# Retuning of the FFN down-projection schedule: per-column-block unit orders and generator lags around the transposed-activation forms

A Trainium2 kernel in Tile, reviewed for correctness before it was run.

## The reference

~~~python
import math
import jax, jax.numpy as jnp
from jax import lax
import numpy as np
D_MODEL = 2048
BATCH = 1
SEQ = 256
DEPTH = 1
CHUNK = 64
Q_BLOCK = 128
ATT_HEADS = 4
ATT_HEAD_DIM = 128
ATT_V_DIM = 2 * ATT_HEAD_DIM
ATT_WIDTH = ATT_HEADS * ATT_V_DIM
ROPE_THETA = 10000.0
CONV_CH = D_MODEL - ATT_WIDTH
CONV_WIDTH = 31
QK_COLS = ATT_HEADS * 2 * ATT_HEAD_DIM
IN_COLS = 2 * QK_COLS + ATT_WIDTH + 2 * CONV_CH
MIX_WIDTH = ATT_WIDTH + CONV_CH
FFN_HIDDEN = int(math.ceil(8 * D_MODEL / 3 / 256) * 256)
EPS = 1e-6
LN_EPS = 1e-5
kernel_name = "hybrid_diffattn_conformerconv_block"
def rms_norm(x, g, eps=EPS):
    xf = x.astype(jnp.float32)
    y = xf * lax.rsqrt(jnp.mean(xf * xf, axis=-1, keepdims=True) + eps)
    return (y * g.astype(jnp.float32)).astype(x.dtype)
def layer_norm(x, g, b, eps=LN_EPS):
    xf = x.astype(jnp.float32)
    mu = jnp.mean(xf, axis=-1, keepdims=True)
    var = jnp.mean(jnp.square(xf - mu), axis=-1, keepdims=True)
    y = (xf - mu) * lax.rsqrt(var + eps)
    return (y * g.astype(jnp.float32) + b.astype(jnp.float32)).astype(x.dtype)
def rope_tables(seq, dim):
    inv_freq = ROPE_THETA ** (-jnp.arange(0, dim, 2, dtype=jnp.float32) / dim)
    ang = jnp.arange(seq, dtype=jnp.float32)[:, None] * inv_freq[None, :]
    ang = jnp.concatenate([ang, ang], axis=-1)
    return jnp.cos(ang), jnp.sin(ang)
def apply_rope(t, cos, sin):
    half = t.shape[-1] // 2
    t1, t2 = t[..., :half], t[..., half:]
    rot = jnp.concatenate([-t2, t1], axis=-1)
    c = cos[None, :, None, None, :].astype(t.dtype)
    s = sin[None, :, None, None, :].astype(t.dtype)
    return t * c + rot * s
def diff_attention(q, k, v, lam):
    B, S, H, _, d = q.shape
    E = v.shape[-1]
    nb = S // Q_BLOCK
    scale = 1.0 / math.sqrt(d)
    qb = q.reshape(B, nb, Q_BLOCK, H, 2, d).transpose(1, 0, 2, 3, 4, 5)
    key_chunk = jnp.arange(S) // CHUNK
    def one_block(args):
        q_blk, i = args
        q_chunk = (i * Q_BLOCK + jnp.arange(Q_BLOCK)) // CHUNK
        s = jnp.einsum('bqhcd,bkhcd->bhcqk', q_blk, k).astype(jnp.float32) * scale
        mask = key_chunk[None, :] <= q_chunk[:, None]
        s = jnp.where(mask[None, None, None], s, -jnp.inf)
        p = jax.nn.softmax(s, axis=-1)
        w = p[:, :, 0] - lam * p[:, :, 1]
        return jnp.einsum('bhqk,bkhe->bqhe', w.astype(v.dtype), v)
    out = lax.map(one_block, (qb, jnp.arange(nb)))
    return out.transpose(1, 0, 2, 3, 4).reshape(B, S, H, E)
def causal_depthwise_conv(u, w, b):
    y = lax.conv_general_dilated(
        u, w.astype(u.dtype), window_strides=(1,), padding=[(CONV_WIDTH - 1, 0)],
        dimension_numbers=('NWC', 'WIO', 'NWC'), feature_group_count=u.shape[-1])
    return y + b.astype(u.dtype)
def setup_inputs(seed: int = 0) -> dict:
    key = jax.random.key(seed)
    ks = jax.random.split(key, 20)
    f32 = jnp.float32
    L = DEPTH
    d = ATT_HEAD_DIM
    nrm = lambda k, shape, s: jax.random.normal(k, shape, f32) * s
    return {
        "x": jax.random.normal(ks[0], (BATCH, SEQ, D_MODEL), f32),
        "norm1_g": 1.0 + nrm(ks[1], (L, D_MODEL), 0.02),
        "w_in": nrm(ks[2], (L, D_MODEL, IN_COLS), D_MODEL ** -0.5),
        "q_norm_g": 1.0 + nrm(ks[3], (L, d), 0.02),
        "k_norm_g": 1.0 + nrm(ks[4], (L, d), 0.02),
        "lambda_q1": nrm(ks[5], (L, d), 0.1),
        "lambda_k1": nrm(ks[6], (L, d), 0.1),
        "lambda_q2": nrm(ks[7], (L, d), 0.1),
        "lambda_k2": nrm(ks[8], (L, d), 0.1),
        "subln_g": 1.0 + nrm(ks[9], (L, ATT_V_DIM), 0.02),
        "conv_w": nrm(ks[10], (L, CONV_WIDTH, 1, CONV_CH), CONV_WIDTH ** -0.5),
        "conv_b": nrm(ks[11], (L, CONV_CH), 0.02),
        "conv_ln_g": 1.0 + nrm(ks[12], (L, CONV_CH), 0.02),
        "conv_ln_b": nrm(ks[13], (L, CONV_CH), 0.02),
        "w_out": nrm(ks[14], (L, MIX_WIDTH, D_MODEL), MIX_WIDTH ** -0.5),
        "norm2_g": 1.0 + nrm(ks[15], (L, D_MODEL), 0.02),
        "w_gate": nrm(ks[16], (L, D_MODEL, FFN_HIDDEN), D_MODEL ** -0.5),
        "w_up": nrm(ks[17], (L, D_MODEL, FFN_HIDDEN), D_MODEL ** -0.5),
        "w_down": nrm(ks[18], (L, FFN_HIDDEN, D_MODEL), FFN_HIDDEN ** -0.5),
    }
def reference(x, norm1_g, w_in, q_norm_g, k_norm_g, lambda_q1, lambda_k1,
              lambda_q2, lambda_k2, subln_g, conv_w, conv_b, conv_ln_g,
              conv_ln_b, w_out, norm2_g, w_gate, w_up, w_down):
    B, S, D = x.shape
    H, d = ATT_HEADS, ATT_HEAD_DIM
    cos, sin = rope_tables(S, d)
    h = x
    for l in range(DEPTH):
        lambda_init = 0.8 - 0.6 * math.exp(-0.3 * l)
        xn = rms_norm(h, norm1_g[l])
        proj = jnp.einsum('bsd,dn->bsn', xn, w_in[l].astype(xn.dtype))
        q, k, v, ga, gg = jnp.split(
            proj, np.cumsum([QK_COLS, QK_COLS, ATT_WIDTH, CONV_CH]).tolist(), axis=-1)
        q = q.reshape(B, S, H, 2, d)
        k = k.reshape(B, S, H, 2, d)
        v = v.reshape(B, S, H, ATT_V_DIM)
        q = apply_rope(rms_norm(q, q_norm_g[l]), cos, sin)
        k = apply_rope(rms_norm(k, k_norm_g[l]), cos, sin)
        lam = (jnp.exp(jnp.sum(lambda_q1[l].astype(jnp.float32) * lambda_k1[l].astype(jnp.float32)))
               - jnp.exp(jnp.sum(lambda_q2[l].astype(jnp.float32) * lambda_k2[l].astype(jnp.float32)))
               + lambda_init)
        att = diff_attention(q, k, v, lam)
        att = rms_norm(att, subln_g[l]) * (1.0 - lambda_init)
        att = att.reshape(B, S, ATT_WIDTH)
        u = ga * jax.nn.sigmoid(gg)
        u = causal_depthwise_conv(u, conv_w[l], conv_b[l])
        u = jax.nn.silu(layer_norm(u, conv_ln_g[l], conv_ln_b[l]))
        mixed = jnp.concatenate([att, u], axis=-1)
        h = h + jnp.einsum('bsm,md->bsd', mixed, w_out[l].astype(mixed.dtype))
        hn = rms_norm(h, norm2_g[l])
        a = jnp.einsum('bsd,df->bsf', hn, w_gate[l].astype(hn.dtype))
        bu = jnp.einsum('bsd,df->bsf', hn, w_up[l].astype(hn.dtype))
        h = h + jnp.einsum('bsf,fd->bsd', jax.nn.silu(a) * bu, w_down[l].astype(hn.dtype))
    return h
_drawn_inputs = setup_inputs
def setup_inputs(seed=0):
    import zlib
    import numpy as np
    out = dict(_drawn_inputs(seed))
    spreads = {}
    factors = {'norm1_g': 2.857,
     'q_norm_g': 5.88,
     'k_norm_g': 5.66,
     'lambda_k2': 3.823,
     'subln_g': 5.333,
     'conv_b': 3.369,
     'conv_ln_g': 6.362,
     'conv_ln_b': 7.004,
     'norm2_g': 4.373}
    for name, (base, spread) in spreads.items():
        noise = np.random.default_rng([zlib.crc32(name.encode()), seed]).standard_normal(out[name].shape)
        drawn = base * np.exp(spread * noise) if base else spread * noise
        out[name] = __import__('jax').numpy.asarray(drawn.astype(out[name].dtype))
    for name, factor in factors.items():
        out[name] = (out[name] * factor).astype(out[name].dtype)
    return out
~~~

## The kernel before

This version passed the check below.

Parts that the change does not touch are left out, as marked.

~~~python
import bisect
import math
from collections import deque
from contextlib import ExitStack
import numpy as np
import concourse.bass as bass
import concourse.tile as tile
from concourse import mybir
from concourse.masks import make_identity
from concourse._compat import with_exitstack
F32 = mybir.dt.float32
F32R = mybir.dt.float32r
AF = mybir.ActivationFunctionType
ALU = mybir.AluOpType
AX = mybir.AxisListType
P = 128
D = 2048
S = 256
NM = S // P
CHUNK = 64
H = 4
DH = 128
E = 2 * DH
CC = 1024
NCT = CC // P
W = 31
FF = 5632
KD = D // P
N = 512
LINE = 128
EPS = 1e-6
LN_EPS = 1e-5
LAMBDA_INIT = 0.8 - 0.6 * math.exp(0.0)
THETA = 10000.0
MASKED = -3.0e38
ROWS = (("norm1_g", "g1", KD), ("norm2_g", "g2", KD), ("subln_g", "sg", 2),
        ("conv_b", "cb", NCT), ("conv_ln_g", "lg", NCT), ("conv_ln_b", "lb", NCT))
VECS = ("q_norm_g", "k_norm_g", "lambda_q1", "lambda_k1", "lambda_q2", "lambda_k2")
NR = sum(n for _, _, n in ROWS)
AT = {key: sum(n for _, _, n in ROWS[:i]) for i, (_, key, _) in enumerate(ROWS)}
NK = 2
WARM = (14, 5)
XPARTS = (range(0, 2), range(2, 4), range(4, 8), range(8, 12), range(12, 16))
CONV_BLOCKS = (1, 1, 2, 2, 2)
AHEAD = 2
RAW_BUFS = 4
AUX = 4
LAG = (3, 2, 6)
HL_BUFS = 4
KTILE_US = 1.30
TAP_US = 0.396
CHAIN_US = 0.127
LO_US = 0.568
FGROUPS = (4, 4, 3)
HK = KD // 2
NS = 4
REST = [k for k in range(KD) if k % HK >= NS]
TWOS = [tuple(REST[i : i + 2]) for i in range(0, len(REST), 2)]
ORDER = "sgGsgGsUUsUu"
FIRST = "gugusgsUsGsU"
Q1, Q6, Q7, Q5, Q2, Q4, Q3, QX = range(8)
PRODUCTS = ((Q6, 5, 1), (Q7, 6, 2), (Q5, 4, 3), (Q1, 0, 5), (Q2, 1, 6), (Q4, 2, 0), (Q3, 3, 4))
DOWN = (dict(pairs=((1, 0), (1, 1), (2, 0)), order="gsGgsGgsuUuUu"),
        dict(pairs=((4, 0), (4, 1), (5, 0)), order="gsGgsGgsuUuUu"),
        dict(pairs=((8, 0), (8, 1), (9, 0)), order="gsGsgsuUu"))
LOAD_AHEAD, DMA_AHEAD, SUMS_AHEAD, HI_AHEAD, LO_AHEAD = 9, 5, 5, 4, 3
BLOCKS = 2 * KD + 1
TO_TRANSPOSE = 5
def rope_constants():
    inv = np.float32(THETA) ** (-np.arange(0, DH, 2, dtype=np.float32) / np.float32(DH))
    ang = np.arange(S, dtype=np.float32)[:, None] * inv[None, :].astype(np.float32)
    c, s = np.cos(ang), np.sin(ang)
    return np.ascontiguousarray(
        np.stack([np.concatenate([c, c], -1), np.concatenate([-s, s], -1)], 1).astype(np.float32)
    )
@with_exitstack
def tile_block(
    ctx: ExitStack,
    tc: tile.TileContext,
    x, conv_w, gains, vecs, rope, wts, out, placed_at,
):
    nc = tc.nc
    PSUM = bass.MemoryType.PSUM
    act, dve, pool, pe, sp = nc.scalar, nc.vector, nc.gpsimd, nc.tensor, nc.sync
    const = ctx.enter_context(tc.tile_pool(name="const", bufs=1))
    wp = ctx.enter_context(tc.tile_pool(name="wp", bufs=4))
    early = ctx.enter_context(tc.tile_pool(name="early", bufs=2))
    prestack = ExitStack()
    pre = prestack.enter_context(tc.tile_pool(name="pre", bufs=2))
    once = prestack.enter_context(tc.tile_pool(name="once", bufs=1))
    small = prestack.enter_context(tc.tile_pool(name="small", bufs=4))
    acc_ps = ctx.enter_context(tc.tile_pool(name="acc", bufs=4, space=PSUM))
    aux_ps = ctx.enter_context(tc.tile_pool(name="aux", bufs=AUX, space=PSUM))
    h = [pre.tile([P, D], F32, tag=f"h{m}", name=f"h{m}", bufs=1) for m in range(NM)]
    rstd2 = [const.tile([P, 1], F32, tag=f"rstd2_{m}", name=f"rstd2_{m}") for m in range(NM)]
    ident = const.tile([P, P], F32, tag="ident", name="ident")
    make_identity(nc, ident)
    arena = [const.tile([P, BLOCKS, P], F32R, tag=f"l{x}", name=f"l{x}") for x in ("hi", "lo")]
    neghalf = once.tile([P, 8], F32, tag="neghalf", name="neghalf")
    pool.memset(neghalf, -0.5)
    def warm_up(n):
        warm = aux_ps.tile([P, N], F32, tag="aux", name="ps_warm")
# ... lines 103 to 105 left out
    rows = pre.tile([NR, P], F32, tag="rows", name="rows", bufs=1)
    act.dma_start(out=rows, in_=gains)
    act.copy(small.tile([P, 8], F32, tag="rsq", name="first"), neghalf)
    cols = once.tile([P, NR], F32, tag="cols", name="cols")
    def gain_columns():
        ps = aux_ps.tile([P, N], F32, tag="aux", name="ps_cols")
        pe.transpose(ps[:, :NR], rows, ident[:NR, :NR])
        act.copy(cols, ps[:, :NR])
    def col(key, k):
        return cols[:, AT[key] + k : AT[key] + k + 1]
    cw = pre.tile([P, LINE * 2], F32, tag="cw", name="cw", bufs=1)[:, : NCT * W].rearrange("p (c w) -> p c w", c=NCT)
    gcs = {}
    neg_lam = once.tile([P, 1], F32, tag="neg_lam", name="neg_lam")
    cw_rows = [pre.tile([W, N], F32, tag="va", name="cw_rows") for _ in range(CC // N)]
    rt = pre.tile([P, NM, 2, DH], F32, tag="vb", name="rt")
    gb = pre.tile([P, 2, DH], F32, tag="att", name="gb", bufs=4)
    lamv = pre.tile([P, 4, DH], F32, tag="vc", name="lamv")
# ... lines 123 to 129 left out
    def late_constants():
        late_loads()
        yield from lag(4)
        pw = aux_ps.tile([P, N], F32, tag="aux", name="ps_cw")
        for ct in range(NCT):
            pe.transpose(pw[:, ct * W : (ct + 1) * W], cw_rows[ct * P // N][:, ct * P % N : ct * P % N + P], ident[:W, :W])
        act.copy(cw.rearrange("p c w -> p (c w)"), pw[:, : NCT * W])
        while not normed:
            yield
        yield from lag(16)
        act.mul(cols[:, AT["sg"] : AT["sg"] + 2], cols[:, AT["sg"] : AT["sg"] + 2], 1.0 - LAMBDA_INIT)
        act.mul(gb[:, 0, :], gb[:, 0, :], 1.0 / math.sqrt(DH))
        hd = DH // 2
        for i, key in enumerate("qk"):
            for m in range(NM):
                t = pre.tile([P, 2, DH], F32, tag=f"gcs{key}{m}", name=f"gcs{key}{m}", bufs=1)
# ... lines 146 to 149 left out
        lp = pre.tile([P, 2, DH], F32, tag="att", name="lp", bufs=4)
        for i in range(2):
            pool.tensor_tensor(lp[:, i, :], lamv[:, 2 * i, :], lamv[:, 2 * i + 1, :], ALU.mult)
        yield from lag(4)
        dve.tensor_reduce(ls, lp, AX.X, ALU.add)
    ls = once.tile([P, 2], F32, tag="ls", name="ls")
    def negative_lambda():
        le = once.tile([P, 2], F32, tag="le", name="le")
# ... lines 158 to 160 left out
    def rsqrt_mean(dst, ss, n, eps):
        k = dst.shape[-1]
        t = small.tile([P, 8], F32, tag="rsq", name="rsq")
# ... lines 164 to 167 left out
    def lhs_pair(pfx, k):
        if k % 2 == 0:
            halves[pfx] = lhs_two(pfx, k)
        return tuple(t[:, k % 2, :] for t in halves[pfx])
    def lhs_two(pfx, k):
        at = slot[0] % (KD // 2) * 4
        slot[0] += 1
        return arena_two(at)
    def arena_two(at):
        return tuple(a[:, at : at + 4].rearrange("p (k m) c -> p k (m c)", k=2) for a in arena)
    def split_scaled(pair, src, scale):
        hi, lo = pair
# ... lines 180 to 184 left out
    def resume():
        for g in list(running):
            if next(g, StopIteration) is StopIteration:
                running.remove(g)
    def lag(n):
        for _ in range(n):
            yield
# ... lines 192 to 205 left out
    def side_step():
        two = side[:2]
        turn[0] += 1
        q = two[turn[0] % len(two)]
        spend(TAP_US if len(two) > 1 else TAP_US + CHAIN_US)
        q.popleft()()
        if not q:
            side.remove(q)
    chunks = []
    before = {}
    def block(w, cols, ks, xs, done=None, bkey=None, first=True, last=True, spare=False, cuts=()):
        ks = list(ks)
        cols = [(cols, N)] if isinstance(cols, int) else cols
        width = sum(n for _, n in cols)
        bkey = bkey if bkey is not None else ("b", len(chunks))
        i = 0
        cuts = list(cuts)
        while i < len(ks):
            part = ks[i : i + (cuts.pop(0) if cuts else NK * N // width)]
            i += len(part)
            chunks.append(dict(w=w, k0=part[0], nk=len(part), cols=cols, width=width, xs=xs, bkey=bkey,
                               first=part[0] == ks[0] and first, last=last and i == len(ks),
                               done=done if i == len(ks) else None, spare=spare, by_dma=False,
                               load=load_chunk, round=round_chunk,
                               split=split_chunk, multiply=multiply))
    next_weight = [0]
    def weights(parts):
        n = sum(w for _, _, _, w in parts)
        src = wts[next_weight[0] : next_weight[0] + P * n].rearrange("(p n) -> p n", n=n)
        placed_at.append((next_weight[0], n, parts))
        next_weight[0] += P * n
        return src
    def load_chunk(c):
        view = lambda t: t.rearrange("p (k n) -> p k n", n=c["width"])[:, : c["nk"]]
        c["view"] = view
        if c.get("spare_raw"):
            c["raw"] = view(early.tile([P, 4 * N], F32, tag="wb", name="raw")[:, : NK * N])
        else:
            c["raw"] = view(wp.tile([P, NK * N], F32, tag="raw", name="raw", bufs=RAW_BUFS))
        ks = c["ks"] if "ks" in c else range(c["k0"], c["k0"] + c["nk"])
        c["src"] = src = weights([(c["w"], k, col, n) for k in ks for col, n in c["cols"]])
        sp.dma_start(out=c["raw"].rearrange("p k n -> p (k n)"), in_=src)
    def round_chunk(c):
        c["hi"] = c["view"](wp.tile([P, NK * N], F32R, tag="whi", name="whi", bufs=HL_BUFS))
        act.copy(c["hi"], c["raw"])
        if c["by_dma"]:
            c["lo"] = c["view"](wp.tile([P, NK * N], F32R, tag="wlo", name="wlo", bufs=HL_BUFS))
            act.activation(c["lo"], c["raw"], AF.Copy, scale=-1.0)
            pool.dma_start(out=c["lo"].rearrange("p k n -> p (k n)"), in_=c["src"].bitcast(F32R), accum_op=ALU.add)
    def split_chunk(c):
        if not c["by_dma"]:
            c["lo"] = c["view"](wp.tile([P, NK * N], F32R, tag="wlo", name="wlo", bufs=HL_BUFS))
            dve.tensor_tensor(c["lo"], c["raw"], c["hi"].bitcast(F32), ALU.subtract)
            spend(LO_US * c["nk"] * c["width"] / N)
    def operand(xs, k):
        while (pair := xs(k)) is None:
            while side:
                side_step()
            resume()
        return pair
    accs = {}
    def multiply(c):
        hi, lo = c["hi"], c["lo"]
        key = c["bkey"]
        if c["first"]:
            if c["spare"]:
# ... lines 272 to 274 left out
                accs[key] = [aux_ps.tile([P, N], F32, tag="aux", name="acc") for _ in range(NM)]
            else:
                accs[key] = [acc_ps.tile([P, N], F32, tag="acc", name="acc") for _ in range(NM)]
# ... lines 278 to 289 left out
        if c is chunks[-1]:
            for m in range(NM):
                for half in (first_half, second_half):
                    for j in range(nk):
                        half(m, j)
        else:
            for j in range(nk):
                for m in range(NM):
# ... lines 298 to 309 left out
    def earlier(at, i, n):
        k = bisect.bisect_left(at, i) - n
        return at[k] if k >= 0 else None
    def may_load(i):
        c = chunks[i]
        if "kind" not in c:
            return False
        if "sides" in c:
            o = earlier(pair_at, i, 2)
            return "hi" in forms and (o is None or o in parted)
        o = earlier(two_at, i, RAW_BUFS)
        return o is None or o in parted or (o in rounded and chunks[o]["by_dma"])
    def load_until(n, forced=False):
        while loaded[0] < min(n, len(chunks)):
            i = loaded[0]
            if not (forced or may_load(i)):
                return
            loaded[0] += 1
            if i in before:
                before[i]()
            chunks[i]["load"](chunks[i])
    def may_sum(i):
        o = earlier(pair_at, i, 1)
        return "sides" not in chunks[i] or (loaded[0] > i and (o is None or o in parted))
    def sums_of(i):
        c = chunks[i]
        if "sides" in c and "t" not in c:
            load_until(i + 1, True)
            o = earlier(pair_at, i, 1)
            if o is not None:
                part_of(o)
            pair_sums(c)
# ... lines 342 to 352 left out
    def run_chunks():
        n = len(chunks)
        pair_at.extend(i for i, c in enumerate(chunks) if "sides" in c)
        two_at.extend(i for i, c in enumerate(chunks) if "kind" in c and "sides" not in c)
        at = dict(part=0, dma=0, sums=0, round=0)
        first = next(i for i, c in enumerate(chunks) if "kind" in c)
        def until(what, do, stop, only=lambda c: True, may=lambda i: True):
            while at[what] < min(n, stop) and may(at[what]):
# ... lines 361 to 363 left out
        for t in range(n):
            if t >= first - AHEAD:
# ... lines 366 to 369 left out
                load_until(t + 1 + LOAD_AHEAD)
            else:
                until("part", part_of, t + 1 + (1 if t < len(XPARTS) else AHEAD))
            part_of(t)
            chunks[t]["multiply"](chunks[t])
# ... lines 375 to 379 left out
    rstd1 = [once.tile([P, 1], F32, tag=f"rstd1_{m}", name=f"rstd1_{m}") for m in range(NM)]
    ss1 = [small.tile([P, D // N], F32, tag=f"ss1_{m}", name=f"ss1_{m}", bufs=1) for m in range(NM)]
    def square_sum(src, accum, **kw):
        junk = pre.tile([P, N], F32, tag="junk", name="junk", bufs=1)
# ... lines 384 to 388 left out
    def x_part(ks):
        for k in ks:
            ps = aux_ps.tile([P, N], F32, tag="aux", name="ps_x")
# ... lines 392 to 395 left out
    def x_rest():
# ... lines 397 to 405 left out
        for m in range(NM):
            ss = small.tile([P, 1], F32, tag="ss1", name="ss1")
# ... lines 408 to 412 left out
    NB = N // P
    HN = N // 2
    UP = NB * (S + W - 1)
    upad = [pre.tile([P, -(-UP // LINE) * LINE], F32, tag=f"upad{b}", name=f"upad{b}", bufs=1)[:, :UP].rearrange(
# ... lines 417 to 419 left out
    y = pre.tile([P, NCT, S], F32, tag="y", name="y", bufs=1)
    def glu_done(c0, nct, ps):
# ... lines 422 to 426 left out
        for m in range(NM):
            sig.append(pre.tile([P, HN], F32, tag="p1", name="sig"))
            act.activation(sig[m][:, :w], ps[m][:, :w], AF.Sigmoid, scale=rstd1[m])
        yield from lag(2)
        us = []
        for m in range(NM):
            u = pre.tile([P, HN], F32, tag="wt", name="u", bufs=4)
            dve.scalar_tensor_tensor(u[:, :w], ps[m][:, w:], rstd1[m], sig[m][:, :w], ALU.mult, ALU.mult)
            us.append(u)
        spend(0.25)
        yield from lag(3)
        yield from room(1)
        pt = aux_ps.tile([P, 2, S], F32, tag="aux", name="ps_u")
# ... lines 440 to 459 left out
    stats = [small.tile([P, 2, dve.BN_STATS_DIM], F32, tag=f"stats{m}", name=f"stats{m}", bufs=1) for m in range(NM)]
    mixc = {}
    mixa = {}
    def conv_back(b):
        pts = []
        yield from lag(3)
        yield from room(2, 2)
        for m in range(NM):
            pt = aux_ps.tile([P, N], F32, tag="aux", name="ps_y")
# ... lines 469 to 476 left out
        held[0] -= 2
        yield from lag(2)
        for m in range(NM):
            dve.bn_stats(stats[m][:, b, :], ytok[m, b])
        spend(0.3)
        if b == 0:
            return
        yield
        act.activation(small.tile([P, 8], F32, tag="rsq", name="first"), neghalf, AF.Silu)
        mv = small.tile([P, NM, 2], F32, tag="mv", name="mv")
        for m in range(NM):
            dve.bn_aggr(mv[:, m, :], stats[m].rearrange("p a b -> p (a b)"))
        lnr = small.tile([P, NM], F32, tag="lnr", name="lnr")
        rsqrt_mean(lnr, mv[:, :, 1], 1.0, LN_EPS)
        lnb = small.tile([P, NM], F32, tag="lnb", name="lnb")
        pool.tensor_tensor(lnb, mv[:, :, 0], lnr, ALU.mult)
        pool.tensor_scalar(lnb, lnb, -1.0, 0.0, ALU.mult, ALU.add)
        yield from lag(2)
        for b in range(2):
            for m in range(NM):
                act.activation(ytok[m, b], ytok[m, b], AF.Identity, bias=lnb[:, m : m + 1], scale=lnr[:, m : m + 1])
            yield
        for b in range(2):
            for t in range(NB // 2):
                yield from room(1)
                pt = aux_ps.tile([P, 2, S], F32, tag="aux", name="ps_ln")
# ... lines 503 to 506 left out
                for j in range(2):
                    ct = b * NB + 2 * t + j
                    z = pre.tile([P, S], F32, tag="p1", name="z")
                    act.activation(z, pt[:, j, :], AF.Silu, bias=col("lb", ct), scale=col("lg", ct))
                    hi = pre.tile([P, S], F32R, tag="mchi", name=f"mchi{ct}", bufs=NCT)
                    lo = pre.tile([P, S], F32R, tag="mclo", name=f"mclo{ct}", bufs=NCT)
# ... lines 513 to 517 left out
    v_sb = [pre.tile([P, H * E], F32, tag=f"v{m}", name=f"v{m}", bufs=1) for m in range(NM)]
    qkT = {key: pre.tile([P, 2 * H, S], F32, tag=f"{key}T", name=f"{key}T", bufs=1) for key in "qk"}
    def qk_done(key, b, ps):
# ... lines 521 to 524 left out
        if key == "q":
# ... lines 526 to 529 left out
            for hd in (2 * b, 2 * b + 1):
                start(attend_scores(hd))
                yield from lag(4)
    placed = set()
    def qk_rows(key, b, m, ps):
        G = N // DH
        spend(1.65)
        ss = small.tile([P, G], F32, tag="ssq", name="ssq")
        for j in range(G):
            square_sum(ps[:, j * DH : (j + 1) * DH], ss[:, j : j + 1], scale=rstd1[m])
        f = small.tile([P, G], F32, tag="fq", name="fq")
        rsqrt_mean(f, ss, DH, EPS)
        pool.tensor_scalar(f, f, rstd1[m], 0.0, ALU.mult, ALU.add)
        yield from lag(LAG[0])
        qn = pre.tile([P, G, DH], F32, tag="va", name="qn")
        for j in range(G):
            act.activation(qn[:, j, :], ps[:, j * DH : (j + 1) * DH], AF.Copy, scale=f[:, j : j + 1])
        yield from lag(LAG[1])
        t1 = pre.tile([P, G, DH], F32, tag="vb", name="t1")
        t2 = pre.tile([P, G, DH], F32, tag="vc", name="t2")
# ... lines 550 to 555 left out
        dve.tensor_tensor(t1, t1, t2, ALU.add)
        yield from lag(LAG[2])
        yield from room(1)
        pt = aux_ps.tile([P, G, P], F32, tag="aux", name="ps_qk")
# ... lines 560 to 564 left out
    def attend_scores(hd):
# ... lines 566 to 568 left out
        for m in range(NM):
            L = (m + 1) * P
            sc = aux_ps.tile([P, 2, S], F32, tag="aux", name="ps_s")
# ... lines 572 to 575 left out
            scs.append(sc)
        yield from lag(2)
        nmxs, prs, sms = [], [], []
        for m in range(NM):
            L = (m + 1) * P
            sc = scs[m]
            dve.memset(sc[:CHUNK, :, L - CHUNK : L], MASKED)
            nmx = small.tile([P, 2], F32, tag="nmx", name="nmx")
            dve.tensor_reduce(nmx, sc[:, :, :L], AX.X, ALU.max, negate=True)
            nmxs.append(nmx)
        spend(0.1)
        yield from lag(3)
        for m in range(NM):
            L = (m + 1) * P
            pr = pre.tile([P, 2, S], F32, tag="pr", name="pr", bufs=4)
            sm = small.tile([P, 2], F32, tag="sm", name="sm")
# ... lines 592 to 596 left out
        held[0] -= 2
        yield from lag(2)
        rs, a1s = [], []
        for m in range(NM):
            r = small.tile([P, 2], F32, tag="r", name="r")
            dve.reciprocal(r, sms[m])
            a1 = small.tile([P, 1], F32, tag="a1", name="a1")
# ... lines 604 to 606 left out
        spend(0.3)
        yield from lag(2)
        p1s = []
        for m in range(NM):
            L = (m + 1) * P
            p1 = pre.tile([P, S], F32, tag="p1", name="p1")
            act.activation(p1[:, :L], prs[m][:, 1, :L], AF.Copy, scale=a1s[m])
            p1s.append(p1)
        yield from lag(2)
        wts = []
        for m in range(NM):
            L = (m + 1) * P
            wt = pre.tile([P, S], F32, tag="wt", name="wt", bufs=4)
            dve.scalar_tensor_tensor(wt[:, :L], prs[m][:, 0, :L], rs[m][:, 0:1], p1s[m][:, :L], ALU.mult, ALU.add)
            wts.append(wt)
        spend(0.4)
        yield from lag(4)
        yield from room(1)
        pt = aux_ps.tile([P, 3, P], F32, tag="aux", name="ps_wt")
# ... lines 626 to 639 left out
    def attend_values(hd):
# ... lines 641 to 645 left out
        o = aux_ps.tile([P, NM, E], F32, tag="aux", name="ps_o")
        for m in range(NM):
            for k in range(m + 1):
                pe.matmul(o[:, m, :], wT[:, (0 if m == 0 else 1 + k), :], v_sb[k][:, hd * E : (hd + 1) * E],
                          start=k == 0, stop=k == m)
        yield
        ss = small.tile([P, NM], F32, tag="sso", name="sso")
        for m in range(NM):
            square_sum(o[:, m, :], ss[:, m : m + 1])
        r = small.tile([P, NM], F32, tag="ro", name="ro")
        rsqrt_mean(r, ss, E, EPS)
        yield from lag(2)
        for m in range(NM):
            at_ = pre.tile([P, E], F32, tag="att", name="att", bufs=4)
# ... lines 660 to 664 left out
        pt = aux_ps.tile([P, 2, S], F32, tag="aux", name="ps_at")
# ... lines 666 to 668 left out
        for e in range(2):
            mixa[2 * hd + e] = lhs_pair("a", 2 * hd + e) if hd >= 2 else tuple(
                pre.tile([P, S], F32R, tag=t, name=t, bufs=4) for t in ("mahi", "malo"))
# ... lines 672 to 675 left out
    ss2 = [once.tile([P, 4], F32, tag=f"ss2_{m}", name=f"ss2_{m}") for m in range(NM)]
    def out_done(n, ps):
# ... lines 678 to 685 left out
        for t in range(0, N // P, 2):
            k = n * (N // P) + t
            yield from room(1)
            pt = aux_ps.tile([P, 2, S], F32, tag="aux", name="ps_h")
# ... lines 690 to 692 left out
            if k % HK == 0:
                hn.append(early.tile([P, HK, S], F32, tag="wb", name="hn"))
# ... lines 695 to 705 left out
        if n == D // N - 1:
            yield
            for m in range(NM):
                ss = small.tile([P, 1], F32, tag="ssh", name="ssh")
# ... lines 710 to 714 left out
            ffn["pool"] = fp = ctx.enter_context(tc.tile_pool(name="ffn", bufs=1))
            spare_lhs.extend(fp.tile([P, 2, 2, S], F32R, tag=f"a{x}", name=f"a{x}") for x in ("hi", "lo"))
# ... lines 717 to 720 left out
    def silu_done(ps):
        yield
        for m in range(NM):
            sil[m] = ffn["pool"].tile([P, N], F32, tag=f"sum{m}", name="sil")
            act.activation(sil[m], ps[m], AF.Silu, scale=rstd2[m])
    def up_done(j, ps):
        fp = ffn["pool"]
        yield
        aa = []
        for m in range(NM):
            a = fp.tile([P, N], F32, tag=f"sum{2 + m}", name="a")
            dve.scalar_tensor_tensor(a, ps[m], rstd2[m], sil[m], ALU.mult, ALU.mult)
            aa.append(a)
        yield
        yield from transposed(j, aa)
    def group_of(j):
        return next(g for g in range(len(FGROUPS)) if j < sum(FGROUPS[: g + 1]))
    def place(g):
        pairs = DOWN[g]["pairs"]
        at = 7 * len(pairs)
        fhi, flo = (a[:, :at].rearrange("p (f q) c -> p f q c", f=7) for a in arena)
        twos = [(j, t) for j in range(sum(FGROUPS[:g]), sum(FGROUPS[: g + 1])) for t in range(2) if (j, t) not in pairs]
        free = [arena_two(i) for i in range(at, BLOCKS - 3, 4)]
        free += [tuple(a[:, i] for a in spare_lhs) for i in range(2)]
        assert len(free) >= len(twos)
        down[g] = dict(forms=(fhi, flo), pairs=pairs, twos=twos, at=dict(zip(twos, free)), ready=set())
    down = {}
    spare_lhs = []
    def transposed(j, aa):
        g = group_of(j)
        if g not in down:
            place(g)
        d = down[g]
        for t in range(N // P // 2):
            pool_, tag = (aux_ps, "aux") if j else (acc_ps, "acc")
            pt = pool_.tile([P, 2, S], F32, tag=tag, name="ps_a")
            for i in range(2):
                for m in range(NM):
                    c = (2 * t + i) * P
                    pe.transpose(pt[:, i, m * P : (m + 1) * P], aa[m][:, c : c + P], ident)
            if (j, t) in d["pairs"]:
                yield from pair_forms(j, t, pt)
            else:
                hi, lo = d["at"][j, t]
                act.copy(hi, pt)
                yield from lag(2)
                dve.tensor_tensor(lo, pt, hi.bitcast(F32), ALU.subtract)
            d["ready"].add((j, t))
            yield from lag(2 if j else 1)
    def pair_forms(j, t, pt):
        fp = ffn["pool"]
        q = down[group_of(j)]["pairs"].index((j, t))
        fhi, flo = (f[:, :, q] for f in down[group_of(j)]["forms"])
        a = fp.tile([P, 2, NM, P], F32, tag="sum0", name="af")
        act.copy(a, pt)
        a11, a21, a12, a22 = a[:, 0, 0], a[:, 0, 1], a[:, 1, 0], a[:, 1, 1]
        act.copy(fhi[:, :2], a[:, :, 0])
        act.activation(fhi[:, 2], a22, AF.Copy, scale=-1.0)
        yield
        f = fp.tile([P, 4, P], F32, tag="sum2" if j else "sum1", name="fs")
        dve.scalar_tensor_tensor(f[:, 1], a21, -1.0, a22, ALU.mult, ALU.subtract)
        dve.scalar_tensor_tensor(f[:, 2], f[:, 1], -1.0, a11, ALU.mult, ALU.subtract)
        dve.tensor_tensor(f[:, 3], a11, a21, ALU.subtract)
        dve.tensor_tensor(f[:, 0], a12, f[:, 2], ALU.subtract)
        act.copy(fhi[:, 3:], f)
        yield
        dve.tensor_tensor(flo[:, :2], a[:, :, 0], fhi[:, :2].bitcast(F32), ALU.subtract)
        dve.scalar_tensor_tensor(flo[:, 2], a22, -1.0, fhi[:, 2].bitcast(F32), ALU.mult, ALU.subtract)
        yield
        dve.tensor_tensor(flo[:, 3:], f, fhi[:, 3:].bitcast(F32), ALU.subtract)
    forms = {}
    def make_forms():
        fp = ffn["pool"]
        rep = fp.tile([P, S], F32, tag="sum1", name="rep")
        for m in range(NM):
            act.activation(rep[:, m * P : (m + 1) * P], ident, AF.Identity, bias=rstd2[m], scale=0.0)
        yield
        ps = aux_ps.tile([P, N], F32, tag="aux", name="ps_r")
        for m in range(NM):
            pe.transpose(ps[:, m * P : (m + 1) * P], rep[:, m * P : (m + 1) * P], ident)
        yield
        rb = fp.tile([P, S], F32, tag="sum2", name="rb")
# ... lines 803 to 810 left out
        chi = fp.tile([P, 2 * nr, S], F32R, tag="chi", name="chi")
        clo = fp.tile([P, 2 * nr, S], F32R, tag="clo", name="clo")
# ... lines 813 to 822 left out
        fhi = fp.tile([P, 7, NS, P], F32R, tag="fhi", name="fhi")
        flo = fp.tile([P, 7, NS, P], F32R, tag="flo", name="flo")
        f = fp.tile([P, 7, NS, P], F32, tag="wh", name="sums", bufs=2)[:, :4]
# ... lines 826 to 842 left out
    def load_pair(c):
        c["b"] = early.tile([P, 4, N], F32, tag="wb", name="wb")
        src = weights([(w, k, col, N) for w, col in c["sides"] for k in c["ks"]])
        sp.dma_start(out=c["b"].rearrange("p k n -> p (k n)"), in_=src)
    def pair_sums(c):
        assert "hi" in forms
        b = c["b"]
        c["t"] = t = ffn["pool"].tile([P, 4, N], F32, tag="wt", name="wt")
# ... lines 851 to 853 left out
    def round_pair(c):
        c["hi"] = ffn["pool"].tile([P, 7, N], F32R, tag="wh", name="wh", bufs=2)
        act.copy(c["hi"][:, 4:], c["b"][:, 1:])
        act.copy(c["hi"][:, :4], c["t"])
    def split_pair(c):
        c["lo"] = ffn["pool"].tile([P, 7, N], F32R, tag="wl", name="wl", bufs=2)
        dve.tensor_tensor(c["lo"][:, 4:], c["b"][:, 1:], c["hi"][:, 4:].bitcast(F32), ALU.subtract)
        dve.tensor_tensor(c["lo"][:, :4], c["t"], c["hi"][:, :4].bitcast(F32), ALU.subtract)
    def sum_bank(c, i):
        sums = c["sums"]
        if i not in sums:
            tag, pool_ = ("acc", acc_ps) if i < 4 else ("aux", aux_ps)
            sums[i] = pool_.tile([P, N], F32, tag=tag, name=f"q{i}")
        return sums[i]
    def multiply_pair(c):
        while not c["ready"](c):
# ... lines 870 to 882 left out
    def multiply_two(c):
        while not c["ready"](c):
            resume()
        hi, lo, plain = c["hi"], c["lo"], c["plain"](c)
        qs = (Q3, QX) if c["kind"] == "u" else (Q2, Q4)
        def first_half(m, i):
            ms = slice(m * P, (m + 1) * P)
# ... lines 890 to 896 left out
        if c is chunks[-1]:
            for m in range(NM):
# ... lines 899 to 901 left out
                if m == 0:
                    start(c["done"](c["sums"]))
                    resume()
            return
        for i in range(2):
            for m in range(NM):
# ... lines 908 to 913 left out
        if c["done"]:
            start(c["done"](c["sums"]))
    def fast_block(order, side_u, side_g, pairs, twos, **kw):
        units, sums = [], {}
        left = dict(s=list(pairs), g=list(twos), u=list(twos))
        for unit in order:
            kind = unit.lower()
            p, ks = left[kind].pop(0)
            c = dict(kind=kind, sums=sums, done=None, first={}, last={}, p=p, ks=ks, by_dma=unit.isupper(), **kw)
            if kind == "s":
                c.update(sides=(side_u, side_g), load=load_pair, round=round_pair, split=split_pair,
                         multiply=multiply_pair, uses=[q for q, _, _ in PRODUCTS])
            else:
                w, col = side_g if kind == "g" else side_u
                c.update(w=w, nk=2, width=N, cols=[(col, N)], load=load_chunk, round=round_chunk, split=split_chunk,
                         multiply=multiply_two, uses=(Q3, QX) if kind == "u" else (Q2, Q4))
            units.append(c)
        assert not any(left.values())
        for q in range(8):
            users = [c for c in units if q in c["uses"]]
            users[0]["first"][q] = users[-1]["last"][q] = True
        chunks.extend(units)
        return units
    def gate_up_block(j, order):
        units = fast_block(order, ("w_up", j * N), ("w_gate", j * N), [(k, (k, k + HK)) for k in range(NS)],
                           [(None, ks) for ks in TWOS], ready=lambda c: "hi" in forms,
                           forms=lambda: (forms["hi"], forms["lo"]),
                           plain=lambda c: [forms["plain"][k] for k in c["ks"]])
        [c for c in units if c["kind"] == "s"][-1]["done"] = products_done
        units[-1].update(done=lambda sums: block_done(j, sums), prompt=True)
    def down_block(g, n):
        last = g == len(FGROUPS) - 1 and n == D // N - 2
        ks = lambda jt: (jt[0] * (N // P) + 2 * jt[1], jt[0] * (N // P) + 2 * jt[1] + 1)
        pairs = DOWN[g]["pairs"]
        twos = [(j, t) for j in range(sum(FGROUPS[:g]), sum(FGROUPS[: g + 1])) for t in range(2) if (j, t) not in pairs]
        units = fast_block(DOWN[g]["order"], ("w_down", n * N), ("w_down", (n + 1) * N),
                           [(q, ks(jt)) for q, jt in enumerate(pairs)], [(jt, ks(jt)) for jt in twos],
                           ready=lambda c: g in down and (pairs[c["p"]] if c["kind"] == "s" else c["p"]) in down[g]["ready"],
                           forms=lambda: down[g]["forms"],
                           plain=lambda c: [tuple(t[:, i, :] for t in down[g]["at"][c["p"]]) for i in range(2)])
        s = [c for c in units if c["kind"] == "s"][-1]
        s["done"] = lambda sums: down_products(n, sums, last)
        units[-1].update(done=lambda sums: down_done(n, sums, last), prompt=True)
    halfway = {}
    def bank_sums(q):
        fp = ffn["pool"]
        w1, u2, u3, w4 = (fp.tile([P, N], F32, tag=f"sum{i}", name=f"sum{i}") for i in range(4))
        dve.tensor_copy(w1, q[Q1])
        dve.tensor_tensor(u2, q[Q6], w1, ALU.add)
        dve.tensor_tensor(u3, q[Q7], u2, ALU.add)
# ... lines 964 to 967 left out
        halfway.update(g=(w1, u3), u=(u2, w4))
    def products_done(q):
        bank_sums(q)
        for t in halfway["g"]:
            act.activation(t, t, AF.Silu)
        yield
    def block_done(j, q):
        while "g" not in halfway:
            yield
        g, u = halfway.pop("g"), halfway.pop("u")
        for m, i in enumerate((Q3, QX)):
            dve.tensor_tensor(u[m], q[i], u[m], ALU.add)
        for m in range(NM):
            dve.tensor_tensor(u[m], u[m], g[m], ALU.mult)
        yield from lag(TO_TRANSPOSE)
        yield from transposed(j, u)
    def add_to_out(m, n, t):
        pool.dma_start(out=out[m * P : (m + 1) * P, n * N : (n + 1) * N], in_=t, accum_op=ALU.add)
    def down_products(n, q, last):
        so_far = None
        if last:
            so_far = ffn["pool"].tile([P, 4, N], F32, tag="wt", name="so_far")[:, :NM]
            pool.dma_start(out=so_far, in_=out[:, n * N : (n + 1) * N].rearrange("(m p) n -> p m n", p=P))
        bank_sums(q)
        for m in range(NM):
            add_to_out(m, n + 1, halfway["g"][m])
        yield
        if last:
            for m in range(NM):
                dve.tensor_tensor(halfway["u"][m], halfway["u"][m], so_far[:, m], ALU.add)
        halfway["added"] = True
    def down_done(n, q, last):
# ... lines 1000 to 1003 left out
        u = halfway.pop("u")
        parts = 2 if last else 1
        w = N // parts
        for m, i in enumerate((Q3, QX)):
# ... lines 1008 to 1017 left out
    QC, KC, VC, AC, GC = 0, 1024, 2048, 3072, 4096
    fx, fh, fa = xT.get, hT.get, actT.get
    fm = lambda k: mixa.get(k) if k < 8 else mixc.get(k - 8)
    c0 = 0
    for nct in CONV_BLOCKS:
        block("w_in", [(GC + c0 * P, nct * P), (AC + c0 * P, nct * P)], range(KD), fx,
              lambda ps, c0=c0, nct=nct: glu_done(c0, nct, ps), cuts=[len(p) for p in XPARTS] if c0 == 0 else ())
        c0 += nct
    for b in range(2):
# ... lines 1027 to 1030 left out
    for ks, first, last in ((range(0, 4), True, False), (range(4, 8), False, False), (range(8, 16), False, True)):
        for n in range(3):
            block("w_out", n * N, ks, fm, (lambda ps, n=n: out_done(n, ps)) if last else None,
                  bkey=("o", n), first=first, last=last, spare=n == 2)
    block("w_out", 3 * N, range(16), fm, lambda ps: out_done(3, ps))
    for i, c in enumerate(chunks[len(XPARTS) : -12]):
        c["spare_raw"] = i % 3 == 2
    j0 = 0
    for g, nb in enumerate(FGROUPS):
        for j in range(j0, j0 + nb):
            if j:
                gate_up_block(j, FIRST if j == 1 else ORDER)
                continue
            block("w_gate", j * N, range(KD), fh, silu_done)
# ... lines 1045 to 1050 left out
    before[0] = lambda: (x_load(XPARTS[0]), gain_columns(), x_part(XPARTS[0]), warm_up(WARM[1]), start(x_rest()))
    before[len(XPARTS)] = lambda: start(late_constants())
    run_chunks()
_FLAT = {"x": (S, D), "conv_w": (1, W, 1, CC)}
_WEIGHTS = {"w_in": (D, 5120), "w_out": (D, D), "w_gate": (D, FF), "w_up": (D, FF), "w_down": (FF, D)}
def kernel(**inputs):
# ... lines 1057 to 1063 left out
    given["rope"] = rope_constants()
    total = sum(a * b for a, b in _WEIGHTS.values())
    flat = np.empty(total, np.float32)
    given["wts"] = flat
    for name, a in given.items():
        a = np.ascontiguousarray(a)
        arrays[f"in_{name}_dram"] = a
        args.append(nc.dram_tensor(f"in_{name}_dram", a.shape, mybir.dt.from_np(a.dtype), kind="ExternalInput").ap())
    args.append(nc.dram_tensor("out_0_dram", (S, D), F32, kind="ExternalOutput").ap())
# ... lines 1073 to 1075 left out
    ws = {name: np.asarray(inputs[name], dtype=np.float32).reshape(shape) for name, shape in _WEIGHTS.items()}
    assert sum(P * n for _, n, _ in placed_at) == total
    for o, n, parts in placed_at:
        tiles = [ws[w][k * P : (k + 1) * P, col : col + c] for w, k, col, c in parts]
        flat[o : o + P * n] = np.concatenate(tiles, axis=1).ravel()
    r = _run(nc, [arrays], core_ids=[0])
    return np.asarray(r.results[0]["out_0_dram"]).reshape(1, S, D)
~~~

## The change

The change lets each down-projection column block have its own unit order, selected by `n // 2`. In the last group it moves a seven-product pair unit to the front, so that PE has ready work while the last hidden block is still being transposed. It shortens the delay before transposing at a group's end, and lengthens the gaps between the ACT and DVE halves of the hi/lo splits so that neither engine waits on the other. `group_of` returns `None` past the last block, so the test for a group's end also works for the final one.

~~~diff
--- before.py
+++ after.py
@@ -59,11 +59,11 @@
 ORDER = "sgGsgGsUUsUu"
 FIRST = "gugusgsUsGsU"
 Q1, Q6, Q7, Q5, Q2, Q4, Q3, QX = range(8)
 PRODUCTS = ((Q6, 5, 1), (Q7, 6, 2), (Q5, 4, 3), (Q1, 0, 5), (Q2, 1, 6), (Q4, 2, 0), (Q3, 3, 4))
-DOWN = (dict(pairs=((1, 0), (1, 1), (2, 0)), order="gsGgsGgsuUuUu"),
-        dict(pairs=((4, 0), (4, 1), (5, 0)), order="gsGgsGgsuUuUu"),
-        dict(pairs=((8, 0), (8, 1), (9, 0)), order="gsGsgsuUu"))
+DOWN = (dict(pairs=((1, 0), (1, 1), (2, 0)), order=("gsGgsGgsuUuUu",) * 2),
+        dict(pairs=((4, 0), (4, 1), (5, 0)), order=("gsGgsGgsuUuUu",) * 2),
+        dict(pairs=((8, 0), (8, 1), (9, 0)), order=("sgsGgsuUu",) * 2))
 LOAD_AHEAD, DMA_AHEAD, SUMS_AHEAD, HI_AHEAD, LO_AHEAD = 9, 5, 5, 4, 3
 BLOCKS = 2 * KD + 1
 TO_TRANSPOSE = 5
 def rope_constants():
@@ -733,9 +733,9 @@
             aa.append(a)
         yield
         yield from transposed(j, aa)
     def group_of(j):
-        return next(g for g in range(len(FGROUPS)) if j < sum(FGROUPS[: g + 1]))
+        return next((g for g in range(len(FGROUPS)) if j < sum(FGROUPS[: g + 1])), None)
     def place(g):
         pairs = DOWN[g]["pairs"]
         at = 7 * len(pairs)
         fhi, flo = (a[:, :at].rearrange("p (f q) c -> p f q c", f=7) for a in arena)
@@ -762,9 +762,9 @@
                 yield from pair_forms(j, t, pt)
             else:
                 hi, lo = d["at"][j, t]
                 act.copy(hi, pt)
-                yield from lag(2)
+                yield from lag(3 if j else 2)
                 dve.tensor_tensor(lo, pt, hi.bitcast(F32), ALU.subtract)
             d["ready"].add((j, t))
             yield from lag(2 if j else 1)
     def pair_forms(j, t, pt):
@@ -775,16 +775,16 @@
         act.copy(a, pt)
         a11, a21, a12, a22 = a[:, 0, 0], a[:, 0, 1], a[:, 1, 0], a[:, 1, 1]
         act.copy(fhi[:, :2], a[:, :, 0])
         act.activation(fhi[:, 2], a22, AF.Copy, scale=-1.0)
-        yield
+        yield from lag(2)
         f = fp.tile([P, 4, P], F32, tag="sum2" if j else "sum1", name="fs")
         dve.scalar_tensor_tensor(f[:, 1], a21, -1.0, a22, ALU.mult, ALU.subtract)
         dve.scalar_tensor_tensor(f[:, 2], f[:, 1], -1.0, a11, ALU.mult, ALU.subtract)
         dve.tensor_tensor(f[:, 3], a11, a21, ALU.subtract)
         dve.tensor_tensor(f[:, 0], a12, f[:, 2], ALU.subtract)
         act.copy(fhi[:, 3:], f)
-        yield
+        yield from lag(2)
         dve.tensor_tensor(flo[:, :2], a[:, :, 0], fhi[:, :2].bitcast(F32), ALU.subtract)
         dve.scalar_tensor_tensor(flo[:, 2], a22, -1.0, fhi[:, 2].bitcast(F32), ALU.mult, ALU.subtract)
         yield
         dve.tensor_tensor(flo[:, 3:], f, fhi[:, 3:].bitcast(F32), ALU.subtract)
@@ -945,9 +945,9 @@
         last = g == len(FGROUPS) - 1 and n == D // N - 2
         ks = lambda jt: (jt[0] * (N // P) + 2 * jt[1], jt[0] * (N // P) + 2 * jt[1] + 1)
         pairs = DOWN[g]["pairs"]
         twos = [(j, t) for j in range(sum(FGROUPS[:g]), sum(FGROUPS[: g + 1])) for t in range(2) if (j, t) not in pairs]
-        units = fast_block(DOWN[g]["order"], ("w_down", n * N), ("w_down", (n + 1) * N),
+        units = fast_block(DOWN[g]["order"][n // 2], ("w_down", n * N), ("w_down", (n + 1) * N),
                            [(q, ks(jt)) for q, jt in enumerate(pairs)], [(jt, ks(jt)) for jt in twos],
                            ready=lambda c: g in down and (pairs[c["p"]] if c["kind"] == "s" else c["p"]) in down[g]["ready"],
                            forms=lambda: down[g]["forms"],
                            plain=lambda c: [tuple(t[:, i, :] for t in down[g]["at"][c["p"]]) for i in range(2)])
@@ -978,9 +978,9 @@
         for m, i in enumerate((Q3, QX)):
             dve.tensor_tensor(u[m], q[i], u[m], ALU.add)
         for m in range(NM):
             dve.tensor_tensor(u[m], u[m], g[m], ALU.mult)
-        yield from lag(TO_TRANSPOSE)
+        yield from lag(TO_TRANSPOSE if group_of(j) == group_of(j + 1) else 3)
         yield from transposed(j, u)
     def add_to_out(m, n, t):
         pool.dma_start(out=out[m * P : (m + 1) * P, n * N : (n + 1) * N], in_=t, accum_op=ALU.add)
     def down_products(n, q, last):
~~~

## The check

The check is the build for the chip, then a run in the instruction-level simulator with its race detector on. The run must end, and the outputs must be finite and agree with the reference within bounds. The ways it can end:

A. it passes
B. a data race: two accesses to the same memory (SBUF, PSUM or DRAM) that nothing orders, a PSUM bank conflict among them
C. a semaphore race: a wait that different increments can meet, or an increment or clear that is not ordered with a wait and can change what the wait sees
D. deadlock or hang: instructions wait on each other for ever, whether the build finds the cycle, the simulator stops, or the run times out
E. NaN or inf turns up in an output or on the way
F. wrong values: finite, but they differ from the reference by more than the check allows
G. a read of memory that was never written or still holds another tile's data, or an access out of bounds
H. the build refuses the kernel: no space, an operand or instruction that the hardware rules do not allow, or a check of the builder such as low-precision accumulation
I. the chip stops the program with an error

## The review, before the run

**Indices and counts.** `last` tests `n == D // N - 2`, and each block covers columns `n` and `n + 1`, so `n` is 0 or 2. `DOWN[g]["order"][n // 2]` therefore reads entry 0 or 1 of a two-entry tuple. Group 2 has six (j, t) units, three of them pairs, leaving three twos. `"sgsGgsuUu"` has three s, three g and three u, so `assert not any(left.values())` holds. `group_of(11)` now gives `None`, and j = 10 takes lag 3 with no StopIteration inside a generator.

**PSUM flags.** `fast_block` derives `first` and `last` from the order. With s in front, Q2, Q4 and Q3 start in that s, as already happens in `ORDER`. Every g precedes the last s, so Q2 and Q4 are complete when `bank_sums` reads them. Q3 and QX end in the final u. Safe.

**Readiness.** The new order reads s(8,0), g(9,1), s(8,1), G(10,0), g(10,1), s(9,0). The pairs and (9,1) come from earlier blocks. G and g on j = 10 spin in `while not c["ready"](c): resume()`, and `block_done(10)` is already running, so the spin ends.

**aux banks (4).** The leading s takes Q2, Q4 and Q3, leaving one slot for `pt` of `transposed(10)`, and QX follows. QX is first written at u (index 6), after the spin on (10,1) at index 4, so both `pt` tiles precede it in code. If `pt` at lag 3 lands before Q2, the four slots still suffice. The old Q2 and Q4 are freed by `bank_sums`, and Q3 and QX by the adds at the head of `block_done`.

**sum0 to sum3 (one slot each).** This is the doubtful place. `af` takes sum0 and `fs` takes sum2 (sum1 only for j = 0), while `u` still lives in sum1 and sum3. If the next `bank_sums` were traced before `pair_forms` finished, w1 would wait for `af`. `fs` would wait for u3, and u3 depends on w1, which is a cycle.

For two pairs (j = 1, 4, 8) the last use moves from 5+3+2+3 = 13 resumes to 5+5+2+5 = 17. All pair-bearing blocks are followed by a gate/up block in `ORDER`, whose last s is unit 9, so ten units run first. The second `pt` moves from 10 to 12 resumes and must precede the first U at index 7, with seven units before it. Two resumes per unit give 20 and 14, which is enough. The inner loops over `i`, `m` and the products make more per unit likely, but those lines are not shown.

At group ends no pair forms remain. The spin on (3,1), (7,1) or (10,1) finishes the transposes before the next `bank_sums`.

**Weight slots.** Number block 10 as 0 to 11 and the two down blocks as 12 to 29. `whi` and `wlo` (4 slots) with DMA_AHEAD 5, HI_AHEAD 4 and LO_AHEAD 3 peak at four. At t=10 units 10, 11, 13 and 15 are live; at t=15 units 15, 16, 18 and 19; at t=19 units 19, 20, 22 and 24.

`wh` (2 slots) holds pairs 9 and 12 at t=8, 12 and 14 at t=10, and 14 and 17 at t=13. `wt` (1 slot): the sums of unit 14 wait for unit 12 to be parted, which happens at t=9. `wb` for unit 14 needs unit 9 parted, which happens at t=6. `so_far` reuses `wt` only after the last pair.

**Arena.** Group 2 forms fill blocks 0–20 and its twos start at 21, 25 and 29. Copies of (10,t) do not overlap what the leading s reads.

**DRAM.** `weights()` records offsets in load order and the host packs from `placed_at`, so a new order repacks itself. The accumulate DMAs and the `so_far` read keep their places.

**Numerics and ordering.** Only the fp32 summation order in the last group changes. Lags move the trace position of instructions, and Tile still derives the dependencies.

Least trusted: the resume count between `pair_forms` and the next QX and `bank_sums`.

A 0.87, B 0.01, C 0.01, D 0.07, E 0.005, F 0.015, G 0.01, H 0.005, I 0.005.

Forecast: A.

## The result

The version passed the check. It also gave the right result on a Trainium2 chip.

## An earlier try

An earlier version of this change deadlocked:

~~~text
DeadlockException: Deadlock detected!
Tile ps_a_8543 (needed by I-8544, InstMatmult from kernel.py::760) is waiting for a slot of tag 'aux' of pool 'aux' (bufs=4); all of that tag's slots are held by q4_8446, q5_8449, q6_8496, q7_8514.
Tile raw_8584 (needed by I-8585, InstDMACopy from kernel.py::247) is waiting for a slot of tag 'raw' (without tag= or offset=, a tile's tag is its name) of pool 'wp' (bufs=4); all of that tag's slots are held by raw_8423, raw_8466, raw_8510, raw_8564.
If the tiles on a line above must be live at the same time, raise bufs= for their tag or give some of them another tag.
  line 1074, in kernel: with tile.TileContext(nc) as tc, tc.manual_schedule():
~~~

From that version to this one:

~~~diff
--- before.py
+++ after.py
@@ -56,19 +56,19 @@
 NS = 4
 REST = [k for k in range(KD) if k % HK >= NS]
 TWOS = [tuple(REST[i : i + 2]) for i in range(0, len(REST), 2)]
 ORDER = "sgGsgGsUUsUu"
 FIRST = "gugusgsUsGsU"
 Q1, Q6, Q7, Q5, Q2, Q4, Q3, QX = range(8)
 PRODUCTS = ((Q6, 5, 1), (Q7, 6, 2), (Q5, 4, 3), (Q1, 0, 5), (Q2, 1, 6), (Q4, 2, 0), (Q3, 3, 4))
 DOWN = (dict(pairs=((1, 0), (1, 1), (2, 0)), order=("gsGgsGgsuUuUu",) * 2),
         dict(pairs=((4, 0), (4, 1), (5, 0)), order=("gsGgsGgsuUuUu",) * 2),
-        dict(pairs=((8, 0), (8, 1), (9, 0)), order=("gsusGgsUu", "sgusGgsUu")))
+        dict(pairs=((8, 0), (8, 1), (9, 0)), order=("sgsGgsuUu",) * 2))
 LOAD_AHEAD, DMA_AHEAD, SUMS_AHEAD, HI_AHEAD, LO_AHEAD = 9, 5, 5, 4, 3
 BLOCKS = 2 * KD + 1
 TO_TRANSPOSE = 5
 def rope_constants():
     inv = np.float32(THETA) ** (-np.arange(0, DH, 2, dtype=np.float32) / np.float32(DH))
     ang = np.arange(S, dtype=np.float32)[:, None] * inv[None, :].astype(np.float32)
     c, s = np.cos(ang), np.sin(ang)
     return np.ascontiguousarray(
         np.stack([np.concatenate([c, c], -1), np.concatenate([-s, s], -1)], 1).astype(np.float32)
@@ -728,19 +728,19 @@
         yield
         aa = []
         for m in range(NM):
             a = fp.tile([P, N], F32, tag=f"sum{2 + m}", name="a")
             dve.scalar_tensor_tensor(a, ps[m], rstd2[m], sil[m], ALU.mult, ALU.mult)
             aa.append(a)
         yield
         yield from transposed(j, aa)
     def group_of(j):
-        return next(g for g in range(len(FGROUPS)) if j < sum(FGROUPS[: g + 1]))
+        return next((g for g in range(len(FGROUPS)) if j < sum(FGROUPS[: g + 1])), None)
     def place(g):
         pairs = DOWN[g]["pairs"]
         at = 7 * len(pairs)
         fhi, flo = (a[:, :at].rearrange("p (f q) c -> p f q c", f=7) for a in arena)
         twos = [(j, t) for j in range(sum(FGROUPS[:g]), sum(FGROUPS[: g + 1])) for t in range(2) if (j, t) not in pairs]
         free = [arena_two(i) for i in range(at, BLOCKS - 3, 4)]
         free += [tuple(a[:, i] for a in spare_lhs) for i in range(2)]
         assert len(free) >= len(twos)
         down[g] = dict(forms=(fhi, flo), pairs=pairs, twos=twos, at=dict(zip(twos, free)), ready=set())
@@ -973,19 +973,19 @@
         yield
     def block_done(j, q):
         while "g" not in halfway:
             yield
         g, u = halfway.pop("g"), halfway.pop("u")
         for m, i in enumerate((Q3, QX)):
             dve.tensor_tensor(u[m], q[i], u[m], ALU.add)
         for m in range(NM):
             dve.tensor_tensor(u[m], u[m], g[m], ALU.mult)
-        yield from lag(TO_TRANSPOSE)
+        yield from lag(TO_TRANSPOSE if group_of(j) == group_of(j + 1) else 3)
         yield from transposed(j, u)
     def add_to_out(m, n, t):
         pool.dma_start(out=out[m * P : (m + 1) * P, n * N : (n + 1) * N], in_=t, accum_op=ALU.add)
     def down_products(n, q, last):
         so_far = None
         if last:
             so_far = ffn["pool"].tile([P, 4, N], F32, tag="wt", name="so_far")[:, :NM]
             pool.dma_start(out=so_far, in_=out[:, n * N : (n + 1) * N].rearrange("(m p) n -> p m n", p=P))
         bank_sums(q)
~~~

## Which parts matter

Each of these was run through the same check:

- the change without its part at lines 63 to 65 (from `DOWN = (dict(pairs=((1, 0), (1, 1), (2, 0)), order="gsGgsGgsuUuUu"),`) of the kernel before: was refused by the build ("AssertionError:  /   line 1075, in kernel: tile_block(tc, *args, placed_at) /   line 1047, in tile_block: down_block(g, n)")
- the change without its part at lines 737 to 737 (from `return next(g for g in range(len(FGROUPS)) if j < sum(FGROUPS[: g + 1]`) of the kernel before: was refused by the build ("RuntimeError: generator raised StopIteration /   line 1075, in kernel: tile_block(tc, *args, placed_at) /   line 1053, in tile_block: run_chunks()")
- the change without its part at lines 766 to 766 (from `yield from lag(2)`) of the kernel before: passed the check

## Why

**The four aux banks decide it.** `acc` and `aux` have four slots each, and every `[P, N]` F32 tile fills one 2 KiB bank. That is all eight PSUM banks, so the tool's advice to raise `bufs=` has nothing to draw on. `sum_bank` puts sums 4 to 7 (Q2, Q4, Q3, QX) in `aux`. The `ps_a` tiles that `transposed` takes for j > 0 need the same four slots.

In the new group 2 order, `"sgsGgsuUu"`, the units run s(8,0), g(9,1), s(8,1), G(10,0), g(10,1), s(9,0), u, U, u. In `aux` the first three open only Q2, Q4 and Q3, which leaves one slot. G and g on j = 10 stop at `while not c["ready"](c): resume()` until `d["ready"].add((j, t))` has run. By then both `ps_a` tiles and their copies out are in the code. QX opens only at index 6, so in this block the ordering comes from a condition and does not depend on any lag. In a gate/up block, where `ready` tests only `forms`, no such condition is shown.

**The earlier try shows the slip.** Its first order was `"gsusGgsUu"`, with a u at index 2. In code order q4 and q5 open first, then q6, then q7_8514, and ps_a_8543 comes after them. The transpose into `ps_a` waits for an aux slot. The four holders get their last products, and the reads that free them, from later units. Those units include the ones on j = 10, which multiply by the copies of `ps_a`. Neither side can move.

The tile numbers fit this block. q4 and q5 stand three apart, as a leading g would open them. q6 follows with an s, and q7 comes soon after with the early u. Whether the waiting tile is (10,0) or (10,1) is not counted out here. The `raw` line looks like a consequence: raw slots are freed by ACT and DVE work that queues behind the copies from `ps_a`. No run isolates this.

**The orders and their index belong together.** Without the tuples the build was refused with an AssertionError from `down_block`. `DOWN[g]["order"][n // 2]` then picks a single character of a string, so units are left over and `assert not any(left.values())` fires. With the tuples, group 2's three s, three g and three u use up three pairs and three twos.

**The default in `next(..., None)` is needed.** `block_done(10)` asks for `group_of(11)`, and the groups end at 11. Without the default, `next` raises inside a generator, which is the "generator raised StopIteration" of the second run. With it, 2 and `None` differ and the lag is 3.

**`lag(3 if j else 2)` is not load-bearing.** The version without it passed.

**The one-slot tags sum0 to sum3** need `pair_forms` to end in code order before the next `bank_sums`. Two pairs now take 17 resumes in place of 13. In `ORDER` ten units come before that point, and the pass shows the room suffices.

**Not settled.**
- Removing the two `lag(2)` in `pair_forms`, or lengthening them: not run.
- The earlier order with only the group-end lag cut to 3: not run.
- The new order with the lag left at 5: not run. By the spin above it should not need the cut.
- The second order of the earlier try, `"sgusGgsUu"`, on its own: not run. All of j = 10 is ready by then.
- Whether the kernel got faster: not shown.

## On a chip

The reported run on a Trainium2 chip gave the right result, so what a simulator pass leaves open has been met once, for that run. The Trainium skill's page "DMA: Bandwidth & Descriptors" says that another DMA's write to the same bytes is lost when it lands between an accumulating DMA's read and its write. The `add_to_out` transfers therefore lean on completion waits on every run, and one chip result shows neither every timing nor the speed of the new schedule.

## The review in hindsight

The forecast was right. The step that decided it is under the aux banks: "QX is first written at u (index 6), after the spin on (10,1) at index 4, so both `pt` tiles precede it in code." The earlier try deadlocked on exactly this point, with a u at index 2 and q4 to q7 holding every aux slot.

The StopIteration and the leftover-unit assertion were also checked against the right lines, and the two runs with a part left out confirm both.

The ranking of risk was defensible but left one thing unsaid. "Least trusted: the resume count between `pair_forms` and the next QX and `bank_sums`" points at a distance in resumes, which rests on an assumed two resumes per unit and on lines not shown; the pass shows it was enough. The place where a small reordering was fatal was the position of the first u against the spin on j = 10. The review rightly treated it in one paragraph as closed, but did not say how little would reopen it.

## What to carry to other kernels

When units of a software schedule are reordered, list for each PSUM tag which unit first opens each accumulator, and check that no scratch tile of that tag is first written, in code order, between the accumulator that takes the last slot and the read that frees one, where that read depends on the scratch tile or on work queued behind it. Prefer an ordering forced by a condition in the code to one that depends on counted yields. When a string becomes a tuple, or a lookup is asked one step past its end, check the index and the end case as well: two runs here failed at the build on those alone.
